# A change to a kernel

A Trainium2 kernel in raw Bass. Each change is traced through the code before it is run; then its result is given, and at the end why.

## The inputs

From the reference program:

~~~python
D_MODEL = 1024
BATCH = 1
SEQ = 512
DEPTH = 2
GRID_W = 64
CTX_LEN = 256
EPS = 1e-6
ROPE_THETA = 10000.0
Q_BLOCK = 128
A_HEADS = 8
A_NOPE = 64
A_ROPE = 32
A_V = 64
A_QK = A_NOPE + A_ROPE
KV_LORA = 256
Q_LORA = 768
A_WIDTH = A_HEADS * A_V
B_HEADS = 4
B_DK = 64
B_DV = 128
B_KW = B_HEADS * B_DK
B_WIDTH = B_HEADS * B_DV
GATE_RANK = 16
GATE_TAU = 16.0
CHUNK = 64
C_HEADS = 16
C_HD = 64
C_WIDTH = C_HEADS * C_HD
WIN_ROWS = 8
WIN_COLS = 16
EVEN_SPLITS = (Q_LORA, KV_LORA, A_ROPE, A_WIDTH, B_KW, B_KW, B_WIDTH, 2 * GATE_RANK, B_WIDTH)
EVEN_IN = sum(EVEN_SPLITS)
ODD_IN = 4 * C_WIDTH
N_EVEN = (DEPTH + 1) // 2
N_ODD = DEPTH // 2
HEAD_DIM = 64
N_HEADS_MOBA = 8
N_HEADS_DIL = 8
N_HEADS_EVEN = N_HEADS_MOBA + N_HEADS_DIL
EVEN_WIDTH = N_HEADS_EVEN * HEAD_DIM
MOBA_BLOCK = 256
MOBA_TOPK = 3
MOBA_Q_CHUNK = 32
DIL_PAIRS = ((128, 1), (512, 4), (2048, 16))
N_HEADS_DIFF = 8
DIFF_HEAD_DIM = 64
DIFF_WIDTH = N_HEADS_DIFF * 2 * DIFF_HEAD_DIM
DIFF_Q_BLOCK = 128
def setup_inputs(seed=0):
    out = dict(first_inputs(seed))
    for name, value in second_inputs(seed + 1).items():
        if name != "x":
            out[name + "_2"] = value
    return out
def setup_inputs(seed=0):
    import zlib
    import numpy as np
    out = dict(_drawn_inputs(seed))
    spreads = {}
    factors = {'norm_g': 2.777,
     'ev_q_norm': 8.0,
     'ev_w_uq': 3.455,
     'ev_kv_norm': 8.0,
     'ev_q_gain': 8.0,
     'ev_k_gain': 8.0,
     'ev_gate_b': 6.049,
     'ev_gla_norm': 5.365,
     'od_q_gain': 8.0,
     'od_k_gain': 8.0,
     'od_rpb': 8.0,
     'even_norm_2': 7.739,
     'odd_lambda_q1_2': 7.984,
     'odd_lambda_k1_2': 5.828,
     'odd_lambda_k2_2': 5.196,
     'odd_subln_2': 3.956,
     'ffn_conv_b_2': 8.0,
     'ffn_norm_2': 3.674}
    for name, (base, spread) in spreads.items():
        noise = np.random.default_rng([zlib.crc32(name.encode()), seed]).standard_normal(out[name].shape)
        drawn = base * np.exp(spread * noise) if base else spread * noise
        out[name] = jnp.asarray(drawn.astype(out[name].dtype))
    for name, factor in factors.items():
        out[name] = (out[name] * factor).astype(out[name].dtype)
    return out
~~~

## The kernel

This version passes the check below. Parts that the changes do not touch are left out, as marked.

~~~python
import math
from contextlib import ExitStack
import numpy as np
import concourse.bass as bass
from concourse import mybir
F32 = mybir.dt.float32
F32R = mybir.dt.float32r
ACT = mybir.ActivationFunctionType
ALU = mybir.AluOpType
AX = mybir.AxisListType
D, L, C = 1024, 512, 256
N = L + C
KC = D // 128
SLOTS, TILE = 8, 1024
D_FF = 2816
FC = D_FF // 128
# ... lines 17 to 27 left out
FIRST_TILE = {}
_at = 0
for _name, _n in STREAM:
    FIRST_TILE[_name] = _at
# ... lines 32 to 35 left out
ADA_TILE = [TILES, TILES + 4, 0, 4]
# ... lines 37 to 52 left out
def program(nc, tokens, cond, weights, vec, con, gate_w, rpb, late, lam_in, out):
    ctx = ExitStack()
    with ctx:
# ... lines 56 to 60 left out
        HT = sbuf("HT", KC * N)
        WT = sbuf("WT", SLOTS * TILE)
        SB = sbuf("SB", 53184 - 2 * KC * N - SLOTS * TILE)
        PS = ctx.enter_context(nc.psum_tensor("PS", [128, 8, 512], F32))
        sems = {}
        def sem(name):
            if name not in sems:
                sems[name] = ctx.enter_context(nc.semaphore(name))
            return sems[name]
# ... lines 70 to 73 left out
        def chunked(t, at, chunks, width, parts=128):
            return t[0:parts, at:at + chunks * width].rearrange("p (c n) -> p c n", c=chunks)
        def view(at, chunks, width, parts=128):
            return chunked(SB, at, chunks, width, parts)
        def hview(at, chunks, width, parts=128):
# ... lines 79 to 82 left out
        W = chunked(WT, 0, SLOTS, TILE)
        con_at = area(NCON)
        vec_at = area(NVEC)
        MOD = SB[:, area(96):top[0]].rearrange("p (c s) -> p c s", s=2)
# ... lines 87 to 93 left out
        BIG = (top[0] + 7) // 8 * 8
# ... lines 95 to 97 left out
        def vec_(name, i=0, parts=128):
            if isinstance(i, int):
                return SB[0:parts, vec_at + VEC[name] + i:vec_at + VEC[name] + i + 1]
            return SB[0:parts, bass.ds(i + (vec_at + VEC[name]), 1)]
        IDENT = con_("ident", 128)
        def over(name, tensor, at, shape):
            return nc.alloc_sbuf_tensor_at(name, shape, F32R, offset=placed[tensor] + 4 * at)
        H_HI = over("H_HI", "SB", BIG + 15360, [128, KC, L])
        H_LO = over("H_LO", "HT", 0, [128, KC, L])
        HN_HI = over("HN_HI", "SB", BIG + 20480, [128, KC, N])
        HN_LO = over("HN_LO", "HT", 0, [128, KC, N])
        W_FIRST = over("W_FIRST", "SB", BIG + 18 * N, [128, 3, 2, TILE])
        RS0 = SB[:, BIG + 1024:BIG + 1024 + N]
        RAW = view(BIG + 2048, 11, TILE)
        W_HALF = over("W_HALF", "SB", BIG + 26624, [128, 2, 2, TILE // 2])
# ... lines 113 to 118 stand in the diff
        KH = view(BIG + GK * N, 8, N, 96)
        V1 = view(BIG + QLAT * N, 6, 512)
        GLOG = [hview(1536 * z, 6, 256) for z in range(2)]
        GVT = hview(3072, 6, 512)
        KTM = view(TMP, 6, 256)
# ... lines 124 to 129 left out
        def tiles(name, n, body):
            g0 = FIRST_TILE[name]
            head = (-g0) % SLOTS + SLOTS
# ... lines 133 to 147 left out
        ev_base = {}
# ... lines 149 to 167 left out
        def wait_projected(eng, name):
            a, d = after(name)
            if a:
                eng.wait_ge(sem("evac_act"), a)
            eng.wait_ge(sem("evac_dve"), d)
# ... lines 173 to 181 left out
        def project_pe(pe, name, n, src, k, ntok, m=128, ready=None):
            a0, d0, split = ev_base[name]
# ... lines 184 to 186 left out
                pe.wait_ge(sem("evac_dve"), d0)
# ... lines 188 to 193 left out
                        pe.wait_ge(sem("evac_dve" if s % 2 else "evac_act"), cnt + (d0 if s % 2 else a0))
                    else:
                        pe.wait_ge(sem("evac_dve"), q * 8 + (s + 1 - banks + d0))
# ... lines 197 to 203 left out
                last.then_inc(sem("tile_used"), 1)
            tiles(name, n, body)(pe)
        class Modulation:
# ... lines 207 to 210 left out
            def pe(self, pe):
                for j in range(4):
# ... lines 213 to 216 left out
                    else:
                        w = W[:, t % SLOTS, :]
                        pe.wait_ge(sem(f"w_ready{t % SLOTS}"), (t // SLOTS + 1) * 16)
# ... lines 220 to 223 left out
                    last.then_inc(sem("raw_used" if self.k < 2 else "tile_used"), 1)
            def copied(self, act):
                if self.k < 2:
                    act.wait_ge(sem("raw_used"), 4 * self.k + 4)
                else:
                    act.wait_ge(sem("tile_used"), self.t0 + 4)
                act.activation(self.row, PS[:, self.bank, :], ACT.Copy).then_inc(sem("ada_copied"), 1)
# ... lines 231 to 238 left out
            def added(self, v):
                v.wait_ge(sem("ada_turned"), self.k + 1)
                at = vec_at + VEC["ada_b"] + self.chunk
                v.tensor_tensor(MOD[:, self.chunk:self.chunk + 4, :], PS[:, self.turned_bank, 0:8].rearrange("p (c s) -> p c s", s=2),
                                SB[:, at:at + 4].unsqueeze(2).broadcast_to([128, 4, 2]), ALU.add).then_inc(sem("mod_added"), 1)
        split_at = {}
# ... lines 245 to 251 left out
        low_at = {"e2_in": 0, "up0": 24, "df_in": 24 + 2 * FC, "up1": 48 + 2 * FC}
        LATE_NORMS = {"e2_in": ("n_e2", "od_out", "even_norm", 0), "up0": ("n_f0", "e2_out", "ffn_norm", 0),
                      "df_in": ("n_df", "down0", "odd_norm", 0), "up1": ("n_f1", "df_out", "ffn_norm", 8)}
        SPARE = X[:, :, L:N]
        XSQ = [SPARE[:, 0:2, :], SPARE[:, 2:4, :]]
        XSUM = SPARE[:, 4:6, :]
# ... lines 258 to 263 left out
        def late_hi_act(act, name):
            h0 = split_at[name][0]
            prev = LATE_NORMS[name][1]
            for c in range(KC):
                act.wait_ge(sem("evac_dve"), evacuated(prev)[1] + c + 1)
                act.activation(H_HI[:, c, :], X[:, c, 0:L], ACT.Identity, bias=NIL, scale=gain_late(name, c)).then_inc(sem("h_hi"), 1)
        def late_squares_act(act, name):
            k = 8 * list(LATE_NORMS).index(name)
            for c in range(KC):
                act.wait_ge(sem("evac_dve"), evacuated(LATE_NORMS[name][1])[1] + c + 1)
# ... lines 274 to 287 stand in the diff
            pe.matmul(PS[:, 7, :], ONES, XSUM, start=True, stop=True).then_inc(sem("summed"), 1)
        def late_rs_act(act, name):
# ... lines 290 to 294 left out
        def residual_split_dve(v, name, add):
            h0 = split_at[name][0]
            for c in range(KC + 1):
                if c < KC:
                    add(c)
                if c >= 1:
                    v.wait_ge(sem("h_hi"), h0 + c)
# ... lines 302 to 325 stand in the diff
                    for k in range(max(scaled_by(t - 1) - 1, 0), scaled_by(t) - 1):
# ... lines 327 to 334 stand in the diff
                g.wait_ge(sem("w_hi"), q * 8 + (w0 + s + 1))
                g.tensor_tensor(W_SPLIT[:, s % 2, 1, :], W[:, slot, :], W_SPLIT[:, s % 2, 0, :].bitcast(F32), ALU.subtract)\
                 .then_inc(sem("w_lo"), 1)
            tiles(name, n, body)(g)
# ... lines 339 to 345 stand in the diff
            act.wait_ge(sem(f"raw_in{8 + t}"), 16)
            act.activation(W_FIRST[:, t, 0, h * 512:h * 512 + 512], RAW[:, 8 + t, h * 512:h * 512 + 512], ACT.Copy)\
               .then_inc(sem("half_hi"), 1)
        def first_lo(g, t, h):
            g.wait_ge(sem("half_hi"), 2 * t + h + 1)
            g.tensor_tensor(W_FIRST[:, t, 1, h * 512:h * 512 + 512], RAW[:, 8 + t, h * 512:h * 512 + 512],
                            W_FIRST[:, t, 0, h * 512:h * 512 + 512].bitcast(F32), ALU.subtract).then_inc(sem("half_lo"), 1)
        def first_pe(pe, t, h):
            pe.wait_ge(sem("half_lo"), 2 * t + h + 1)
            for c in range(4 * h, 4 * h + 4):
                if t == 0:
                    pe.wait_ge(sem("h_lo"), c + 1)
                hi, lo = (W_FIRST[:, t, k, c * 128:c * 128 + 128] for k in range(2))
                for b, at, end in halves(N):
                    dst = PS[:, 2 * t + b, 0:end - at]
# ... lines 361 to 364 left out
        def split_halves_act(act, name, n, take):
            g0, w0 = FIRST_TILE[name], half_at[name]
            def body(q, s, rnd, slot):
                early = name == "ev_in" and isinstance(q, int)
                if early and 8 * q + s < 3:
                    return
                act.wait_ge(sem(f"w_ready{slot}"), (rnd + 1) * 16)
                for h in range(2):
# ... lines 373 to 376 left out
                    else:
                        act.wait_ge(sem("tile_used"), q * 8 + (g0 + s))
# ... lines 379 to 386 left out
        def split_halves_pool(g, name, n):
            w0 = half_at[name]
            def body(q, s, rnd, slot):
                for h in range(2):
# ... lines 391 to 394 left out
                    g.tensor_tensor(W_HALF[:, h, 1, :], W[:, slot, h * 512:h * 512 + 512],
                                    W_HALF[:, h, 0, :].bitcast(F32), ALU.subtract).then_inc(sem("half_lo"), 1)
            tiles(name, n, body)(g)
        def project_halves_pe(pe, name, n, ntok, first=None):
            a0, d0, split = ev_base[name]
            w0 = half_at[name]
            if a0:
                pe.wait_ge(sem("evac_act"), a0)
                pe.wait_ge(sem("evac_dve"), d0)
            banks = 8 if ntok == L else 4
            def body(q, s, rnd, slot):
# ... lines 406 to 408 left out
                if not (isinstance(q, int) and 8 * q + s < banks):
                    cnt = q * 4 + ((s // 2 - 3) if banks == 8 else ((s - 4) // 2 + 1))
                    pe.wait_ge(sem("evac_dve" if s % 2 else "evac_act"), cnt + (d0 if s % 2 else a0))
                for h in range(2):
                    pe.wait_ge(sem("half_lo"), q * 16 + (2 * (w0 + s) + h + 1))
                    for c in range(4 * h, 4 * h + 4):
                        if first is not None and isinstance(q, int) and 8 * q + s == 0:
                            pe.wait_ge(sem("h_lo"), first + c + 1)
                        hi, lo = (W_HALF[:, h, k, (c % 4) * 128:(c % 4) * 128 + 128] for k in range(2))
                        for b, at, end in halves(ntok):
                            dst = PS[:, s if banks == 8 else 2 * (s % 4) + b, 0:end - at]
                            pe.matmul(dst, hi, HN_HI[:, c, at:end], start=(c == 0), stop=False)
                            pe.matmul(dst, hi, HN_LO[:, c, at:end], start=False, stop=False)
# ... lines 422 to 427 stand in the diff
            i = norm(LATE_NORMS[name][0], 0)[0]
# ... lines 429 to 443 stand in the diff
                    last = pe.matmul(PS[:, s, :], lo, H_HI[:, c, :], start=False, stop=(c == KC - 1))
                last.then_inc(sem("tile_used"), 1)
# ... lines 446 to 450 left out
        def evac_act(act, name, n, dst, ntok, m=128):
            g0 = FIRST_TILE[name]
            def body(q, s, rnd, slot):
                if s % 2 == 0:
                    act.wait_ge(sem("tile_used"), q * 8 + (g0 + s + 1))
                    act.activation(dst[:, q * 8 + s, 0:ntok], result(s, ntok, m), ACT.Copy)\
                       .then_inc(sem("evac_act"), 1)
            tiles(name, n, body)(act)
        def evac_dve(v, name, n, dst, ntok, m=128):
            g0 = FIRST_TILE[name]
            def body(q, s, rnd, slot):
                if s % 2:
                    if name == "ev_in" and isinstance(q, int) and 8 * q + s < 3:
                        v.wait_ge(sem("ev_early"), s + 1)
                    else:
                        v.wait_ge(sem("tile_used"), q * 8 + (g0 + s + 1))
                    v.tensor_copy(dst[:, q * 8 + s, 0:ntok], result(s, ntok, m)).then_inc(sem("evac_dve"), 1)
            tiles(name, n, body)(v)
        def residual_one(v, name, ntok, gate):
            g0 = FIRST_TILE[name]
            def add(t):
                v.wait_ge(sem("tile_used"), g0 + t + 1)
# ... lines 473 to 479 left out
                last.then_inc(sem("evac_dve"), 1)
# ... lines 481 to 495 left out
        def norm_act(act, name, src, sq, chunks, ntok, width, eps, rs, ready):
            i, c0 = norm(name, chunks)
            if callable(ready):
                ready(act)
            for c in range(chunks):
                if not callable(ready):
                    act.wait_ge(sem("evac_dve"), evacuated(ready)[1] + c + 1)
                act.activation(sq[:, c, 0:ntok], src[:, c, 0:ntok], ACT.Square).then_inc(sem("squared"), 1)
# ... lines 504 to 507 left out
        def norm_some_pe(pe, name, sq, some, chunks, ntok, at=0):
            i, c0 = norm(name, chunks)
            for c in some:
                pe.wait_ge(sem("squared"), c0 + c + 1)
# ... lines 512 to 517 left out
        def norm_dve(v, name, src, dst, chunks, ntok, rs, gain):
            i, c0 = norm(name, chunks)
# ... lines 520 to 531 left out
        class Projected:
            made = []
            def __init__(self, name, early):
                self.name, self.early, self.k = name, early, len(Projected.made)
                Projected.made.append(name)
                self.g0, self.w0, self.low0 = FIRST_TILE[name], split_at[name][1], low_at[name]
                self.h0 = split_at[name][0]
                self.i = norm(LATE_NORMS[name][0], 0)[0]
                self.prev = LATE_NORMS[name][1]
                self.d0 = after(self.prev)[1]
# ... lines 542 to 544 left out
                self.CS = SB[:, BIG + 14336:BIG + 14336 + L]
                self.SN = SB[:, BIG + 14848:BIG + 14848 + L]
                self.RC = STAT[:, 56:60]
            def value_bank(self, half, tb):
# ... lines 549 to 557 stand in the diff
                                             start=True, stop=True)
                        last.then_inc(sem("col_summed"), 1)
                    if t == 5:
                        pe.wait_ge(sem("rc_log"), self.k + 1)
                    pe.wait_ge(sem("w_low"), self.low0 + t + 1)
                    hi, lo = (W_SPLIT[:, t % 2, k, :] for k in range(2))
                    if t < 16:
                        if t < 6:
                            pe.wait_ge(sem("evac_dve"), self.d0 - 7 + t)
# ... lines 567 to 574 stand in the diff
                            pe.matmul(dst, whi, H_LO[:, c, :], start=False, stop=False)
                            last = pe.matmul(dst, wlo, H_HI[:, c, :], start=False, stop=(c == KC - 1))
                        last.then_inc(sem("tile_used"), 1)
                    else:
                        half, pair = (t - 16) // 4, (t - 16) % 4
                        for c in range(2):
                            for tb in range(4):
                                if pair == 0 and c == 0:
                                    if half == 0:
                                        pe.wait_ge(sem("qk_raw"), self.raw0 + 13 + tb)
                                    elif tb < 2:
                                        pe.wait_ge(sem("qk_raw"), self.raw0 + 11 + tb)
                                    else:
                                        pe.wait_ge(sem("qk_sin"), self.turn0 + 13 + tb)
                                dst = PS[:, self.value_bank(half, tb), :]
                                hhi, hlo = (x[:, 2 * pair + c, tb * 128:tb * 128 + 128] for x in (H_HI, H_LO))
                                first, end = pair == 0 and c == 0, pair == 3 and c == 1
                                pe.matmul(dst, hhi, hi[:, c * 512:c * 512 + 512], start=first, stop=False)
                                pe.matmul(dst, hhi, lo[:, c * 512:c * 512 + 512], start=False, stop=False)
                                last = pe.matmul(dst, hlo, hi[:, c * 512:c * 512 + 512], start=False, stop=end)
                                if end and tb < 3:
                                    last.then_inc(sem("v_ready"), 1)
                        last.then_inc(sem("tile_used"), 1)
                    if 4 <= t < 20:
                        r = t - 4
                        pe.wait_ge(sem("qk_raw"), self.raw0 + r + 1)
                        if r < 2:
                            pe.wait_ge(sem("rs_log"), self.i + 1)
                        else:
# ... lines 604 to 627 stand in the diff
                        act.activation(QKE[:, k, :], PS[:, k % 6, :], ACT.Copy).then_inc(sem("qk_raw"), 1)
                    if k in (19, 23):
                        half = (k - 16) // 4
                        act.wait_ge(sem("rc_ready"), self.k + 1)
                        for tb in range(4):
                            if tb < 3:
                                act.wait_ge(sem("v_ready"), 6 * self.k + 3 * half + tb + 1)
                            else:
                                act.wait_ge(sem("tile_used"), self.g0 + k + 1)
                            act.activation(VTE[:, tb, half * 512:half * 512 + 512], PS[:, self.value_bank(half, tb), :], ACT.Identity,
# ... lines 638 to 644 stand in the diff
                v.wait_ge(sem("qk_raw"), self.raw0 + r + 1)
                if r >= 2:
                    v.wait_ge(sem("qk_done"), self.turn0 + r - 1)
                v.tensor_tensor(self.T1[:, r % 2, :], x, self.CS, ALU.mult).then_inc(sem("qk_cos"), 1)
                v.wait_ge(sem("qk_turned"), self.turn0 + r + 1)
                v.tensor_tensor(self.T2[:, r % 2, :], PS[:, 6 + r % 2, :], self.SN, ALU.mult).then_inc(sem("qk_sin"), 1)
                v.wait_ge(sem("qk_cos"), self.turn0 + r + 1)
# ... lines 652 to 666 stand in the diff
                        v.tensor_tensor(pieces(self.SN), pieces(std[2]), XRS, ALU.mult).then_inc(sem("tables"), 1)
                        v.wait_ge(sem("tables"), 2 * self.k + 2)
# ... lines 669 to 676 left out
        class Latent:
# ... lines 678 to 698 left out
            def tile(self, pe, i):
                bank = 2 * (i % 2)
                if i < 8:
                    t = self.uq + i
                    pe.wait_ge(sem(f"w_ready{t % SLOTS}"), (t // SLOTS + 1) * 16)
# ... lines 704 to 718 left out
                    last.then_inc(sem("tile_used"), 1)
# ... lines 720 to 722 left out
                if u == 0:
                    pe.wait_ge(sem(f"w_ready{t % SLOTS}"), (t // SLOTS + 1) * 16)
# ... lines 725 to 734 left out
                last.then_inc(sem("tile_used" if u == 3 else "k_projected"), 1)
            def k_projected(self, eng, j):
                if j % 4 == 3:
                    eng.wait_ge(sem("tile_used"), self.ukv + j // 4 + 1)
# ... lines 739 to 771 left out
                last.then_inc(sem("tile_used" if b == 5 else "v_projected"), 1)
# ... lines 773 to 857 left out
                        act.wait_ge(sem("tile_used"), self.uq + i + 1)
# ... lines 859 to 884 left out
                                act.wait_ge(sem("tile_used"), self.ukv + 3)
# ... lines 886 to 932 left out
        class Window:
# ... lines 934 to 968 left out
                    eng.wait_ge(sem("evac_dve"), self.d0 + u // 2 + 1)
# ... lines 970 to 973 left out
                    eng.wait_ge(sem("evac_dve"), self.vd0 + k // 2 + 1)
# ... lines 975 to 980 left out
                    eng.wait_ge(sem("tile_used"), self.g0 + u + 1)
            def value_done(self, eng, k):
                if k % 6 == 5:
                    eng.wait_ge(sem("tile_used"), self.g0 + 24 + 4 * (k // 6) + 4)
# ... lines 985 to 994 left out
            def out_pe(self, pe):
                for t in range(8):
                    if t >= 4:
                        pe.wait_ge(sem("evac_dve"), self.d_ev + t - 3)
                    for h in range(2):
                        pe.wait_ge(sem("half_lo"), 2 * (self.gate0 + t) + h + 1)
                        for c in range(4 * h, 4 * h + 4):
# ... lines 1002 to 1004 left out
                            for b, at, end in halves(N):
                                dst = PS[:, 2 * (t % 4) + b, 0:end - at]
# ... lines 1007 to 1009 left out
                        last.then_inc(sem("tile_used" if h else "half_used"), 1)
            def norm_pe(self, pe):
                pe.wait_ge(sem("evac_dve"), self.d_ev + 6)
# ... lines 1013 to 1019 left out
                pe.wait_ge(sem("evac_dve"), self.d_ev + 7)
# ... lines 1021 to 1035 left out
            def unit_pe(self, pe, u):
# ... lines 1037 to 1039 left out
                    pe.wait_ge(sem("evac_dve"), self.d_ev + 8)
                if u == 8:
                    pe.wait_ge(sem("h_lo"), 2 * KC)
                for p in self.before[u]:
                    self.evacuated(pe, p)
                for h in range(2):
                    pe.wait_ge(sem("half_lo"), 2 * (self.w0 + u) - 4 + h + 1)
                    for c in range(4 * h, 4 * h + 4):
                        hi, lo = (W_HALF[:, h, k, (c % 4) * 128:(c % 4) * 128 + 128] for k in range(2))
                        for b, at, end in halves(self.tokens(u)):
                            dst = PS[:, self.banks(u)[b], 0:end - at]
# ... lines 1051 to 1053 left out
                    last.then_inc(sem("tile_used" if h else "half_used"), 1)
# ... lines 1055 to 1082 left out
                        last.then_inc(sem("tile_used" if h else "half_used"), 1)
# ... lines 1084 to 1096 left out
                    act.wait_ge(sem("tile_used"), g if t else FIRST_TILE["ev_in"] + EV_CHUNKS)
# ... lines 1098 to 1104 left out
                    act.wait_ge(sem("tile_used"), g)
                act.activation(W_HALF[:, h, 0, :], W[:, g % SLOTS, h * 512:h * 512 + 512], ACT.Copy).then_inc(sem("half_hi"), 1)
            def square_x(self, act, c):
                act.wait_ge(sem("evac_dve"), self.d_ev + c + 1)
                if c >= 2:
                    act.wait_ge(sem("od_added"), c - 1)
                act.activation(self.SQX[:, c % 2, :], X[:, c, :], ACT.Square).then_inc(sem("squared"), 1)
# ... lines 1112 to 1154 left out
            def take(self, act, u):
                self.done(act, u)
                act.activation(self.out(u), self.ps(u), ACT.Copy).then_inc(sem("evac_act"), 1)
# ... lines 1158 to 1186 left out
            def out_dve(self, v):
# ... lines 1188 to 1191 left out
                add = residual_one(v, "ev_out", N, lambda t, b: MOD[:, 16 + t, b:b + 1])
# ... lines 1193 to 1198 left out
                        v.wait_ge(sem("evac_dve"), self.d_ev + t + 1)
# ... lines 1200 to 1220 left out
                                               HN_HI[:, c - 1, L:N].bitcast(F32), ALU.add, ALU.subtract).then_inc(sem("h_lo"), 1)
# ... lines 1222 to 1224 left out
                v.wait_ge(sem("squared"), norm("n_od", 8)[1] + c + 1)
# ... lines 1226 to 1234 left out
                        v.tensor_copy(self.out(u), self.ps(u)).then_inc(sem("evac_dve"), 1)
# ... lines 1236 to 1240 left out
                    self.take_value(v, lambda o, i: v.tensor_copy(o, i), k).then_inc(sem("evac_dve"), 1)
# ... lines 1242 to 1259 left out
                eng.wait_ge(sem("evac_dve"), d)
# ... lines 1261 to 1625 left out
        QKE, VTE = view(BIG, 16, L), view(BIG + 8192, 4, D)
# ... lines 1627 to 1648 left out
        G = view(BIG, FC, L)
# ... lines 1650 to 1668 left out
        def _(sp):
# ... lines 1670 to 1675 left out
            for s in range(SLOTS):
                sp.dma_start(W[:, s, :], weights[s]).then_inc(sem(f"w_ready{s}"), 16)
            for k in range(9, 11):
                sp.dma_start(RAW[:, k, :], weights[TILES + k]).then_inc(sem(f"raw_in{k}"), 16)
            for s in range(SLOTS):
                sp.wait_ge(sem("tile_used"), s + 1)
                sp.dma_start(W[:, s, :], weights[SLOTS + s]).then_inc(sem(f"w_ready{s}"), 16)
                if s == 1:
                    sp.dma_start(SB[:, con_at:con_at + NCON], con).then_inc(sem("con_in"), 16)
                    sp.dma_start(GWB, gate_w).then_inc(sem("con_in"), 16)
            def weights_until(r0, r1):
                with sp.Fori(r0, r1) as r:
                    for s in range(SLOTS):
                        sp.wait_ge(sem("tile_used"), r * SLOTS + (s + 1 - SLOTS))
                        sp.dma_start(W[:, s, :], weights[r * SLOTS + s]).then_inc(sem(f"w_ready{s}"), 16)
# ... lines 1691 to 1700 left out
            sp.wait_ge(sem("tile_used"), FIRST_TILE["od_v"] + 8)
# ... lines 1702 to 1714 left out
            for g in range(TILES // SLOTS * SLOTS, TILES):
                sp.wait_ge(sem("tile_used"), g + 1 - SLOTS)
                sp.dma_start(W[:, g % SLOTS, :], weights[g]).then_inc(sem(f"w_ready{g % SLOTS}"), 16)
# ... lines 1718 to 1722 left out
        def _(g):
# ... lines 1724 to 1731 left out
                g.memset(EPSV[:, at:at + 1], value).then_inc(sem("ones_set"), 1)
            split_halves_pool(g, "ev_in", EV_CHUNKS)
# ... lines 1734 to 1744 stand in the diff
            pe.wait_ge(sem("cond_silu"), 1)
            pe.wait_ge(sem("vec_in"), 16)
# ... lines 1747 to 1780 left out
            pe.wait_ge(sem("evac_dve"), after("ev_in")[1] - 1)
# ... lines 1782 to 1866 left out
            att_od.pe(pe)
            att_od.wait(pe)
# ... lines 1869 to 1880 stand in the diff
                        last = pe.matmul(PS[:, n, :], lo, G_HI[:, s % 2, :], start=False, stop=end)
                        if end and n < 7:
                            last.then_inc(sem("down_done"), 1)
                    last.then_inc(sem("tile_used"), 1)
                tiles(f"down{l}", FC, body)(pe)
# ... lines 1886 to 1899 left out
            pe.wait_ge(sem("evac_dve"), evacuated("down1")[1] + 2)
            norm_pe(pe, "n_fin", H5, KC, L)
        @block.scalar
        def _(act):
# ... lines 1904 to 1908 left out
            for c in range(KC):
                if c % 2 == 0:
                    act.wait_ge(sem(f"x_in{c // 2}"), 16)
                act.activation(H[:, c, :], X[:, c, :], ACT.Square).then_inc(sem("squared"), 1)
# ... lines 1913 to 1917 left out
            def modulated(c):
# ... lines 1919 to 1924 left out
                act.activation(HN_HI[:, c, :], H[:, c, :], ACT.Copy).then_inc(sem("h_hi"), 1)
# ... lines 1926 to 1943 left out
                        act.wait_ge(sem("tile_used"), q * 8 + (FIRST_TILE["ev_in"] + s + 1))
# ... lines 1945 to 2002 left out
            def ffn_act(l):
                def body(q, s):
                    act.wait_ge(sem("evac_dve"), q * 8 + (ev_base[f"up{l}"][1] + s + 1))
                    if not (isinstance(q, int) and 8 * q + s < 4):
                        act.wait_ge(sem("acted"), q * 4 + ((s - 4) // 2 + 1 + FC * l))
                    if isinstance(q, int):
# ... lines 2009 to 2012 left out
                    if s % 2:
                        act.wait_ge(sem("conved"), q * 8 + (44 * l + s))
# ... lines 2015 to 2020 stand in the diff
                    act.wait_ge(sem("acted"), q * 8 + (FC * l + s + 1))
                    act.activation(G_HI[:, s % 2, :], G[:, q * 8 + s, :], ACT.Copy).then_inc(sem("g_hi"), 1)
                tiles(f"down{l}", FC, down)(act)
# ... lines 2024 to 2035 left out
        def _(v):
# ... lines 2037 to 2042 left out
            for n, (a, b) in enumerate([(0, 1), (2, 3), (0, 2), (4, 5), (0, 4), (6, 7), (0, 6)]):
                v.wait_ge(sem("squared"), b + 1)
                if n:
                    v.wait_ge(sem("sq_added"), n)
                v.tensor_tensor(H[:, a, :], H[:, a, :], H[:, b, :], ALU.add).then_inc(sem("sq_added"), 1)
            v.wait_ge(sem("rs_ready"), 1)
            for part in range(2):
# ... lines 2050 to 2056 left out
                for c in range(4 * part, 4 * part + 5):
# ... lines 2058 to 2061 left out
                    if c > 4 * part:
                        v.wait_ge(sem("h_hi"), c)
                        v.tensor_tensor(HN_LO[:, c - 1, :], H[:, c - 1, :], HN_HI[:, c - 1, :].bitcast(F32), ALU.subtract)\
                         .then_inc(sem("h_lo"), 1)
# ... lines 2066 to 2076 left out
            for u in range(9):
                v.wait_ge(sem("gla_turn"), u + 1)
                dst = GVT[:, u, :] if u < 6 else KTM[:, 2 * (u - 6):2 * (u - 6) + 2, :].rearrange("p b n -> p (b n)")
# ... lines 2080 to 2145 left out
            def ffn_dve(l):
                name = f"up{l}"
                g0, d0, w0 = FIRST_TILE[name], ev_base[name][1], split_at[name][1]
                def conv(q, s):
                    if isinstance(q, int):
# ... lines 2151 to 2155 left out
                    v.scalar_tensor_tensor(a[:, 1:L], u[:, 0:L - 1], w1, a[:, 1:L], ALU.mult, ALU.add)\
                     .then_inc(sem("conv_mid"), 1)
                    v.wait_ge(sem("conv_mid"), q * 8 + (44 * l + s + 1))
                    v.scalar_tensor_tensor(a[:, 2:L], u[:, 0:L - 2], w0, a[:, 2:L], ALU.mult, ALU.add)\
                     .then_inc(sem("conved"), 1)
                    if s % 2:
# ... lines 2162 to 2167 stand in the diff
                        v.wait_ge(sem("conved"), q * 8 + (44 * l + s - 1))
# ... lines 2169 to 2180 stand in the diff
                        conv(*behind(q, s, 3))
                    else:
                        for k in range(scaled_by(t - 1), scaled_by(t)):
# ... lines 2184 to 2186 left out
                tiles(name, 2 * FC, body)(v)
                for t in range(2 * FC - 2, 2 * FC + 1):
# ... lines 2189 to 2198 stand in the diff
                    if n < 7:
                        v.wait_ge(sem("down_done"), 7 * l + n + 1)
                    else:
                        v.wait_ge(sem("tile_used"), FIRST_TILE[f"down{l}"] + FC)
# ... lines 2203 to 2209 stand in the diff
            att_e.dve(v)
# ... lines 2211 to 2216 stand in the diff
            P2 = LAMS.rearrange("p (k d) -> p k d", k=4)
            chain.link(v.tensor_tensor(P2[:, 0:2, :], P2[:, 0:2, :], P2[:, 2:4, :], ALU.mult))
            v.tensor_reduce(STAT[:, 26:28], P2[:, 0:2, :], AX.X, ALU.add).then_inc(sem("lam_dots"), 1)
            v.wait_ge(sem("lam_exp"), 1)
            chain.link(v.tensor_tensor(NLAM, STAT[:, 29:30], STAT[:, 28:29], ALU.subtract))
            chain.link(v.tensor_scalar(NLAM, NLAM, LAMBDA_INIT, None, ALU.subtract))
            qkv_df.heads(v)
            att_df.dve(v)
# ... lines 2225 to 2230 stand in the diff
            norm_dve(v, "n_fin", X, H5, KC, L, RS[:, 0:L], gain_vec("final_norm"))
def _constants():
# ... lines 2233 to 2267 left out
    at = 0
# ... lines 2269 to 2279 left out
def kernel(**inputs):
# ... lines 2281 to 2291 left out
    at = np.cumsum([0, 768, 256, 32, 512, 256, 256, 512, 32, 512])
# ... lines 2293 to 2299 left out
    for k, part_at in enumerate(ADA):
        first = ADA_TILE[k] if k < 4 else FIRST_TILE["ada1"] + 4 * (k - 4) if k < 10 else FIRST_TILE["ada2"] + 4 * (k - 10)
# ... lines 2302 to 2306 left out
    dst = weights[FIRST_TILE["ukv"]:FIRST_TILE["ukv"] + 3].reshape(3, 128, 2, 512)
# ... lines 2308 to 2324 left out
    for l in range(2):
        up = a["ffn_w_up_2"][l].reshape(D, 2, FC, 128).transpose(0, 2, 1, 3).reshape(D, 2 * D_FF)
# ... lines 2327 to 2380 left out
~~~

## The check

Each version is built for the chip and then run in the instruction-level simulator with its race detector on. The run must end, and the outputs must be finite and agree with the reference within bounds. A version can fail by a data race, a semaphore race, a deadlock, NaN or inf, wrong values, a read of memory that it has not written, or a refusal by the build. The simulator fills memory that was never written with NaN and refuses most reads of bytes that still belong to an earlier tile. The race detector takes semaphore waits and drains, with what follows from them, as order. Queue order serves between TensorE's matmuls and transposes, except in the row-tile case below; on another engine it does not order a compute instruction's write after an earlier compute instruction's read, whatever the distance. It also counts as data races, when nothing orders them, two engines on one PSUM bank and 32-partition quadrant, reads included; two matmuls from different row tiles of one tiling mode into one bank and quadrant; and two Pool instructions in which different Q7 cores both read or both write the same 16 partitions, the cores being counted from each operand's start partition. A wait on an engine's compute instruction covers its earlier compute instructions. Most reads of SBUF or PSUM bytes last written under another tensor's name are refused, padding included.

## Change 1, to the kernel above

~~~diff
--- before.py
+++ after.py
@@ -113,6 +113,9 @@
         G_HI = over("G_HI", "HT", KC * L, [128, 2, L])
         G_LO = over("G_LO", "HT", KC * L + 2 * L, [128, 2, L])
         W_SPLIT = over("W_SPLIT", "SB", BIG + 19456, [128, 2, 2, TILE])
+        W_EARLY = over("W_EARLY", "SB", BIG + 4096, [128, 2, 2, TILE])
+        def split_of(t):
+            return W_EARLY[:, t] if t < 2 else W_SPLIT[:, t % 2]
         PROJ = view(BIG, EV_CHUNKS, N)
         TMP = BIG + EV_CHUNKS * N
         QH = hview(0, 8, N, 96)
@@ -274,14 +277,14 @@
                 if c >= 2:
                     act.wait_ge(sem("sq_taken"), k + c - 1)
                 act.activation(XSQ[c % 2], pieces(X[:, c, 0:L]), ACT.Square).then_inc(sem("squared"), 1)
-        def late_sum_pool(g, name):
+        def late_sum_dve(v, name):
             k = 8 * list(LATE_NORMS).index(name)
             c0 = norm(LATE_NORMS[name][0], 0)[1]
             for c in range(1, KC):
-                g.wait_ge(sem("squared"), c0 + c + 1)
+                v.wait_ge(sem("squared"), c0 + c + 1)
                 if c > 1:
-                    g.wait_ge(sem("sq_taken"), k + c)
-                g.tensor_tensor(XSUM, XSQ[0] if c == 1 else XSUM, XSQ[c % 2], ALU.add).then_inc(sem("sq_taken"), 2 if c == 1 else 1)
+                    v.wait_ge(sem("sq_taken"), k + c)
+                v.tensor_tensor(XSUM, XSQ[0] if c == 1 else XSUM, XSQ[c % 2], ALU.add).then_inc(sem("sq_taken"), 2 if c == 1 else 1)
         def late_sum_pe(pe, name):
             pe.wait_ge(sem("sq_taken"), 8 * list(LATE_NORMS).index(name) + 8)
             pe.wait_ge(sem("evac_dve"), after(LATE_NORMS[name][1])[1])
@@ -302,24 +305,25 @@
                     v.scalar_tensor_tensor(H_LO[:, c - 1, :], X[:, c - 1, 0:L], gain_late(name, c - 1), H_HI[:, c - 1, :].bitcast(F32),
                                            ALU.mult, ALU.subtract).then_inc(sem("h_lo"), 1)
         def scaled_by(t):
-            return max(0, min(t - 1, 2 * (t - 3)))
+            return max(0, min(t - 1, 2 * (t - 4)))
         def behind(q, s, k):
             return (q if s >= k else q - 1), (s - k) % 8
         def split_w_act(act, name, take, before=None):
             g0, (h0, w0, n) = FIRST_TILE[name], split_at[name]
             def body(q, s, rnd, slot):
                 t = 8 * q + s if isinstance(q, int) else None
-                if t == 2:
+                if t == 0:
+                    before(act)
+                if t == 4:
                     late_hi_act(act, name)
                     late_squares_act(act, name)
+                act.wait_ge(sem(f"w_ready{slot}"), (rnd + 1) * 16)
+                if t is None or t >= 4:
+                    act.wait_ge(sem("tile_used"), q * 8 + (g0 + s - 1))
+                dst = W_SPLIT[:, s % 2] if t is None else split_of(t)
+                act.activation(dst[:, 0, :], W[:, slot, :], ACT.Copy).then_inc(sem("w_hi"), 1)
                 if t == 4:
                     late_rs_act(act, name)
-                act.wait_ge(sem(f"w_ready{slot}"), (rnd + 1) * 16)
-                if t is None or t >= 2:
-                    act.wait_ge(sem("tile_used"), q * 8 + (g0 + s - 1))
-                elif t == 0:
-                    before(act)
-                act.activation(W_SPLIT[:, s % 2, 0, :], W[:, slot, :], ACT.Copy).then_inc(sem("w_hi"), 1)
                 if take and t is None:
                     take(*behind(q, s, 3))
                 elif take:
@@ -327,8 +331,18 @@
                         take(k // 8, k % 8)
             tiles(name, n, body)(act)
             if take:
-                for t in range(n - 3, n):
-                    take(t // 8, t % 8)
+                take((n - 3) // 8, (n - 3) % 8)
+                for k in range(2):
+                    down_split(act, name, k)
+                    take((n - 2 + k) // 8, (n - 2 + k) % 8)
+        def down_split(act, name, k):
+            l = int(name[2])
+            at = FIRST_TILE[f"down{l}"] + k
+            act.wait_ge(sem("acted"), FC * l + k + 1)
+            act.activation(G_HI[:, k, :], G[:, k, :], ACT.Copy).then_inc(sem("g_hi"), 1)
+            act.wait_ge(sem(f"w_ready{at % SLOTS}"), (at // SLOTS + 1) * 16)
+            act.wait_ge(sem("tile_used"), at - 1)
+            act.activation(W_SPLIT[:, k, 0, :], W[:, at % SLOTS, :], ACT.Copy).then_inc(sem("w_hi"), 1)
         def split_w_pool(g, name):
             h0, w0, n = split_at[name]
             def body(q, s, rnd, slot):
@@ -339,7 +353,7 @@
         def low_w_dve(v, name, t, slot):
             w0 = split_at[name][1]
             v.wait_ge(sem("w_hi"), w0 + t + 1)
-            v.tensor_tensor(W_SPLIT[:, t % 2, 1, :], W[:, slot, :], W_SPLIT[:, t % 2, 0, :].bitcast(F32), ALU.subtract)\
+            v.tensor_tensor(split_of(t)[:, 1, :], W[:, slot, :], split_of(t)[:, 0, :].bitcast(F32), ALU.subtract)\
              .then_inc(sem("w_low"), 1)
         half_at = {"ev_in": 0, "ev_out": EV_CHUNKS, "od_q": EV_CHUNKS + 8}
         def first_hi(act, t, h):
@@ -422,6 +436,24 @@
                             last = pe.matmul(dst, lo, HN_HI[:, c, at:end], start=False, stop=(c == KC - 1))
                     last.then_inc(sem("tile_used" if h else "half_used"), 1)
             tiles(name, n, body)(pe)
+        def first_two_pe(pe, name, banks_free):
+            h0, low0 = split_at[name][0], low_at[name]
+            pe.wait_ge(sem("w_low"), low0 + 2)
+            for k in range(KC + 1):
+                for t in range(2):
+                    c = k - t
+                    if not 0 <= c < KC:
+                        continue
+                    if c == 0:
+                        pe.wait_ge(sem("evac_dve"), banks_free + t + 1)
+                    if t == 0:
+                        pe.wait_ge(sem("h_lo"), h0 + c + 1)
+                    hi, lo = (W_EARLY[:, t, x, c * 128:c * 128 + 128] for x in range(2))
+                    pe.matmul(PS[:, t, :], hi, H_HI[:, c, :], start=(c == 0), stop=False)
+                    pe.matmul(PS[:, t, :], hi, H_LO[:, c, :], start=False, stop=False)
+                    last = pe.matmul(PS[:, t, :], lo, H_HI[:, c, :], start=False, stop=(c == KC - 1))
+                    if c == KC - 1:
+                        last.then_inc(sem("tile_used"), 1)
         def project_split_pe(pe, name):
             a0, d0, split = ev_base[name]
             h0, w0, n = split_at[name]
@@ -429,15 +461,17 @@
             pe.wait_ge(sem("evac_act"), a0)
             def body(q, s, rnd, slot):
                 t = 8 * q + s if isinstance(q, int) else None
-                if t == 3:
+                if t == 0:
+                    first_two_pe(pe, name, d0 - 8)
+                if t is not None and t < 2:
+                    return
+                if t == 4:
                     late_sum_pe(pe, name)
                 pe.wait_ge(sem("w_low"), q * 8 + (low_at[name] + s + 1))
                 pe.wait_ge(sem("evac_dve"), q * 8 + (s - 7 + d0))
                 if t == 7:
                     pe.wait_ge(sem("rs_log"), i + 1)
                 for c in range(KC):
-                    if isinstance(q, int) and 8 * q + s == 0:
-                        pe.wait_ge(sem("h_lo"), h0 + c + 1)
                     hi, lo = (W_SPLIT[:, s % 2, k, c * 128:c * 128 + 128] for k in range(2))
                     pe.matmul(PS[:, s, :], hi, H_HI[:, c, :], start=(c == 0), stop=False)
                     pe.matmul(PS[:, s, :], hi, H_LO[:, c, :], start=False, stop=False)
@@ -549,9 +583,9 @@
                 return tb + 4 * half
             def pe(self, pe):
                 pe.wait_ge(sem("evac_act"), after(self.prev)[0])
-                for t in range(24):
-                    slot = (self.g0 + t) % SLOTS
-                    if t == 3:
+                first_two_pe(pe, self.name, self.d0 - 8)
+                for t in range(2, 24):
+                    if t == 4:
                         late_sum_pe(pe, self.name)
                         for tb in range(4):
                             last = pe.matmul(PS[:, 5, tb:tb + 1], XSUM[:, tb // 2, (tb % 2) * 128:(tb % 2) * 128 + 128], ONES[:, 0:1],
@@ -567,8 +601,6 @@
                         else:
                             pe.wait_ge(sem("qk_raw"), self.raw0 + t - 5)
                         for c in range(KC):
-                            if t == 0:
-                                pe.wait_ge(sem("h_lo"), self.h0 + c + 1)
                             whi, wlo = hi[:, c * 128:c * 128 + 128], lo[:, c * 128:c * 128 + 128]
                             dst = PS[:, t % 6, :]
                             pe.matmul(dst, whi, H_HI[:, c, :], start=(c == 0), stop=False)
@@ -604,24 +636,33 @@
                             pe.wait_ge(sem("qk_sin"), self.turn0 + r - 1)
                         pe.matmul(PS[:, 6 + r % 2, :], std[0], QKE[:, r, :], start=True, stop=True).then_inc(sem("qk_turned"), 1)
             def act(self, act, before=None):
+                if before:
+                    before(act)
                 for t in range(26):
-                    if t == (1 if self.early else 2):
+                    if t == (3 if self.early else 4):
                         late_hi_act(act, self.name)
-                    if t == 2:
+                    if t == 4:
                         late_squares_act(act, self.name)
+                    if t < 24:
+                        act.wait_ge(sem(f"w_ready{(self.g0 + t) % SLOTS}"), ((self.g0 + t) // SLOTS + 1) * 16)
+                        if t >= 4:
+                            act.wait_ge(sem("tile_used"), self.g0 + t - 1)
+                        elif self.early and t >= 2:
+                            act.wait_ge(sem("tile_used"), self.g0 + t - 3)
+                        act.activation(split_of(t)[:, 0, :], W[:, (self.g0 + t) % SLOTS, :], ACT.Copy).then_inc(sem("w_hi"), 1)
                     if t == 4:
                         late_rs_act(act, self.name)
+                    if t == 5:
                         act.wait_ge(sem("col_summed"), self.k + 1)
                         act.activation(self.RC, PS[:, 5, 0:4], ACT.Ln, bias=EPSV[:, 0:1], scale=1.0 / D).then_inc(sem("rc_log"), 1)
                         act.wait_ge(sem("rc_log"), self.k + 1)
                         act.activation(self.RC, self.RC, ACT.Exp, scale=-0.5).then_inc(sem("rc_ready"), 1)
-                    if t < 24:
-                        act.wait_ge(sem(f"w_ready{(self.g0 + t) % SLOTS}"), ((self.g0 + t) // SLOTS + 1) * 16)
-                        if t >= 2 or self.early:
-                            act.wait_ge(sem("tile_used"), self.g0 + t - 1)
-                        elif t == 0:
-                            before(act)
-                        act.activation(W_SPLIT[:, t % 2, 0, :], W[:, (self.g0 + t) % SLOTS, :], ACT.Copy).then_inc(sem("w_hi"), 1)
+                    if t < 4:
+                        continue
+                    if t == 4:
+                        for k in range(2):
+                            act.wait_ge(sem("tile_used"), self.g0 + k + 1)
+                            act.activation(QKE[:, k, :], PS[:, k % 6, :], ACT.Copy).then_inc(sem("qk_raw"), 1)
                     k = t - 2
                     if 0 <= k < 16:
                         act.wait_ge(sem("tile_used"), self.g0 + k + 1)
@@ -638,7 +679,7 @@
                                            bias=NIL, scale=self.RC[:, tb:tb + 1]).then_inc(sem("v_out"), 1)
             def low(self, v, t):
                 v.wait_ge(sem("w_hi"), self.w0 + t + 1)
-                v.tensor_tensor(W_SPLIT[:, t % 2, 1, :], W[:, (self.g0 + t) % SLOTS, :], W_SPLIT[:, t % 2, 0, :].bitcast(F32), ALU.subtract)\
+                v.tensor_tensor(split_of(t)[:, 1, :], W[:, (self.g0 + t) % SLOTS, :], split_of(t)[:, 0, :].bitcast(F32), ALU.subtract)\
                  .then_inc(sem("w_low"), 1)
             def turned(self, v, r):
                 x = QKE[:, r, :]
@@ -652,15 +693,15 @@
                 v.wait_ge(sem("qk_sin"), self.turn0 + r + 1)
                 v.tensor_tensor(x, self.T1[:, r % 2, :], self.T2[:, r % 2, :], ALU.add).then_inc(sem("qk_done"), 1)
             def dve(self, v, add):
-                self.low(v, 0)
-                if not self.early:
-                    self.low(v, 1)
+                for t in range(3 if self.early else 4):
+                    self.low(v, t)
                 residual_split_dve(v, self.name, add)
                 if self.early:
-                    self.low(v, 1)
-                for t in range(2, 24):
+                    self.low(v, 3)
+                late_sum_dve(v, self.name)
+                for t in range(4, 24):
                     self.low(v, t)
-                    if t == 4:
+                    if t == 5:
                         v.wait_ge(sem("rs_ready"), self.i + 1)
                         v.wait_ge(sem("late_in"), 32)
                         v.tensor_tensor(pieces(self.CS), pieces(std[1]), XRS, ALU.mult).then_inc(sem("tables"), 1)
@@ -1734,11 +1775,7 @@
             g.wait_ge(sem("con_in"), 32)
             latent.pool(g)
             window.pool(g)
-            late_sum_pool(g, "e2_in")
-            late_sum_pool(g, "up0")
             split_w_pool(g, "down0")
-            late_sum_pool(g, "df_in")
-            late_sum_pool(g, "up1")
             split_w_pool(g, "down1")
         @block.tensor
         def _(pe):
@@ -1869,12 +1906,14 @@
             project_pe(pe, "od_out", 8, QO, KC, L)
             def ffn_pe(l):
                 project_split_pe(pe, f"up{l}")
-                wait_projected(pe, f"up{l}")
+                d0 = ev_base[f"up{l}"][1]
                 def body(q, s, rnd, slot):
                     first, end = (isinstance(q, int) and 8 * q + s == k for k in (0, FC - 1))
                     pe.wait_ge(sem("w_lo"), q * 8 + (lo_at[f"down{l}"] + s + 1))
                     pe.wait_ge(sem("g_lo"), q * 8 + (FC * l + s + 1))
-                    for n in range(8):
+                    for n in [4, 5, 6, 7, 0, 1, 2, 3] if first else range(8):
+                        if first:
+                            pe.wait_ge(sem("evac_dve"), d0 + 36 + (n + 4) % 8 + 1)
                         hi, lo = (W_SPLIT[:, s % 2, k, n * 128:n * 128 + 128] for k in range(2))
                         pe.matmul(PS[:, n, :], hi, G_HI[:, s % 2, :], start=first, stop=False)
                         pe.matmul(PS[:, n, :], hi, G_LO[:, s % 2, :], start=False, stop=False)
@@ -2015,6 +2054,8 @@
                         act.activation(SG[:, (s // 2) % 2, :], ACC[:, (s - 1) % 4, :], ACT.Silu).then_inc(sem("gate_silu"), 1)
                 split_w_act(act, f"up{l}", body, att_df.wait if l else att_e.wait)
                 def down(q, s, rnd, slot):
+                    if isinstance(q, int) and 8 * q + s < 2:
+                        return
                     act.wait_ge(sem(f"w_ready{slot}"), (rnd + 1) * 16)
                     act.wait_ge(sem("tile_used"), q * 8 + (FIRST_TILE[f"down{l}"] + s - 1))
                     act.activation(W_SPLIT[:, s % 2, 0, :], W[:, slot, :], ACT.Copy).then_inc(sem("w_hi"), 1)
@@ -2162,6 +2203,10 @@
                         v.wait_ge(sem("conved"), q * 8 + (44 * l + s + 1))
                         v.wait_ge(sem("gate_silu"), q * 4 + (FC * l + s // 2 + 1))
                         v.tensor_tensor(G[:, q * 4 + s // 2, :], a, SG[:, (s // 2) % 2, :], ALU.mult).then_inc(sem("acted"), 1)
+                def low_g(q, s):
+                    v.wait_ge(sem("g_hi"), q * 8 + (FC * l + s + 1))
+                    v.tensor_tensor(G_LO[:, s % 2, :], G[:, q * 8 + s, :], G_HI[:, s % 2, :].bitcast(F32), ALU.subtract)\
+                     .then_inc(sem("g_lo"), 1)
                 def scaled(q, s):
                     v.wait_ge(sem("tile_used"), q * 8 + (g0 + s + 1))
                     if not (isinstance(q, int) and 8 * q + s < 2):
@@ -2169,12 +2214,12 @@
                     v.tensor_tensor(pieces(UT[:, s % 2, :]), pieces(PS[:, s, :]), XRS, ALU.mult).then_inc(sem("evac_dve"), 1)
                 def body(q, s, rnd, slot):
                     t = 8 * q + s if isinstance(q, int) else None
-                    if t is not None and t < 2:
+                    if t is not None and t < 4:
                         return
                     v.wait_ge(sem("w_hi"), q * 8 + (w0 + s + 1))
                     v.tensor_tensor(W_SPLIT[:, s % 2, 1, :], W[:, slot, :], W_SPLIT[:, s % 2, 0, :].bitcast(F32), ALU.subtract)\
                      .then_inc(sem("w_low"), 1)
-                    if t == 4:
+                    if t == 5:
                         v.wait_ge(sem("rs_ready"), norm(LATE_NORMS[name][0], 0)[0] + 1)
                     if t is None:
                         scaled(*behind(q, s, 2))
@@ -2189,10 +2234,11 @@
                     if t < 2 * FC:
                         scaled(t // 8, t % 8)
                     conv((t - 1) // 8, (t - 1) % 8)
+                    if t < 2 * FC:
+                        low_g(0, t - 2 * FC + 2)
                 def low(q, s, rnd, slot):
-                    v.wait_ge(sem("g_hi"), q * 8 + (FC * l + s + 1))
-                    v.tensor_tensor(G_LO[:, s % 2, :], G[:, q * 8 + s, :], G_HI[:, s % 2, :].bitcast(F32), ALU.subtract)\
-                     .then_inc(sem("g_lo"), 1)
+                    if not (isinstance(q, int) and 8 * q + s < 2):
+                        low_g(q, s)
                 tiles(f"down{l}", FC, low)(v)
             def down_one(l):
                 def add(n):
@@ -2203,7 +2249,7 @@
                     v.tensor_tensor(X[:, n, 0:L], PS[:, n, :], X[:, n, 0:L], ALU.add).then_inc(sem("evac_dve"), 1)
                 return add
             def low_first(name):
-                for t in range(2):
+                for t in range(4):
                     low_w_dve(v, name, t, (FIRST_TILE[name] + t) % SLOTS)
             qkv_e2.dve(v, residual_one(v, "od_out", L, lambda t, b: MOD[:, 40 + t, 0:1]))
             qkv_e2.heads(v)
@@ -2211,6 +2257,7 @@
             att_e.wait(v)
             low_first("up0")
             residual_split_dve(v, "up0", residual_one(v, "e2_out", L, None))
+            late_sum_dve(v, "up0")
             ffn_dve(0)
             qkv_df.dve(v, down_one(0))
             v.wait_ge(sem("lam_in"), 16)
@@ -2225,6 +2272,7 @@
             att_df.wait(v)
             low_first("up1")
             residual_split_dve(v, "up1", residual_one(v, "df_out", L, None))
+            late_sum_dve(v, "up1")
             ffn_dve(1)
             for n in range(8):
                 down_one(1)(n)
~~~

### Trace

1. Inventory, in diff order.
- `W_EARLY`, a new F32R alias at BIG+4096, 4096 words; `split_of` picks it for tiles 0 and 1.
- `late_sum_pool` becomes `late_sum_dve` (XSUM, XSQ, `sq_taken`).
- `scaled_by` shifts by one tile.
- `split_w_act` calls `before` at t=0, late work at t=4, and gains `down_split` at its tail.
- `low_w_dve` and `Projected.low` go through `split_of`.
- New `first_two_pe` interleaves tiles 0 and 1 in banks 0 and 1; both PE loops use it.
- `Projected.act` and `.dve` are reordered; rc work moves to t=5.
- Pool sums are dropped.
- Down tile 0 gets a rotated bank order with per-bank `evac_dve` waits.
- Down tiles 0 and 1 are split early (`g_hi`, `g_lo`, `w_hi`).
- `low_first` does four tiles, and `late_sum_dve` calls are added.

2. Bytes of `W_EARLY`. It covers BIG+4096 to BIG+8192. `QKE` is BIG to BIG+8192, so chunks 8..15 overlap; `G` chunks 8..15 overlap; `VTE` (BIG+8192), CS/SN (BIG+14336), H_HI (BIG+15360) and W_SPLIT (BIG+19456) do not. Half 0 is written by ACT, half 1 by DVE, all 1024 columns, and PE waits `low0 + 2` before reading, so no unwritten byte is read under that name. QKE chunk 8 is rewritten at ACT t=10, after `tile_used` for tiles 0 and 1. G chunk 8 is written far later. Both later owners write their chunks whole.

3. Does `df_in` overwrite G while down0 still needs it? Here `before` is None, so t=0 waits only `w_ready`. The slot of tile g0 was reloaded after tile g0-8, down tile 14, which waited on `g_lo` for chunks 0..14. `W_EARLY[:, 0]` is chunks 8..11. For t=1 the load follows down tile 15, covering chunk 15, the last of 12..15. `g_lo` follows `g_hi`, so ACT's own reads are ordered too. Closed without relying on ACT queue order.

4. W_SPLIT for the early phase: t=2 waits `g0 + t - 3` = g0-1, so down tile 20 (slot 0) is used; t=3 waits g0, so tile 21 (slot 1). Right parities. DVE does `low` 0..2 before the residual, matching ACT, which starts `late_hi_act` at t=3; DVE then does low(3), produced right after `late_hi_act`. No cycle.

5. The non-early order: ACT splits 0..3 after `before`, then late_hi, then squares. Square c=2 waits `sq_taken` k+1. DVE reaches `late_sum_dve` after the residual, whose `h_hi` waits are all met before the squares. c=1 adds 2, so c=2's wait k+2 holds and c=7 ends at k+8, the count PE wants. XSQ[1] is rewritten at c=3 after k+2, which is after its read at c=1. XSUM's older PE readers are behind ACT's earlier `summed` and `col_summed` waits.

6. PE and ACT at t=4. PE finishes tiles 2 and 3 (w_low 4), then the sum in bank 7 after all eight residual evacuations. ACT split 4 needs tile 2 used, then `late_rs_act`. In `Projected`, PE's column sums in bank 5 precede tile 5, which waits `rc_log`. ACT t=5 splits tile 5 needing tile 3, then does rc. QKE 0,1 are taken at t=4 and then k=2, so `qk_raw` keeps its order; PE r=0 after tile 4 waits `qk_raw` 1, produced without needing tile 5. The DVE lines that place `turned` are left out; tables now come at t=5, which fits any use no earlier than that.

7. `first_two_pe`: `banks_free` = d0-8, so bank 0 waits d0-7 and bank 1 d0-6, the evacuations of those banks. Accumulation groups sit in different banks, so the Trainium skill's PSUM page, where a start clears bits over one bank, leaves them independent. `h_lo` is waited at each c by t=0, and t=1 trails by one. `tile_used` rises for tile 0 (k=7) then tile 1 (k=8).

8. `scaled_by`: t=4 gives 0, 5 gives 2, 6 gives 4, 7 gives 6, 8 gives 7. DVE waits `rs_ready` at t=5. Takes run 0; 1,2; 3,4; 5, which at t=8 equals t-3, the steady rule. At t=6 scaled(2) needs conv(0), done after take(0) at ACT t=5; conv(1) needs take(1), after split 6, which only needs tile 4. PE tile 8 needs one evacuation. No loop of waits.

9. Tail of up (n=44): ACT take(41), down_split(0), take(42), down_split(1), take(43). DVE: scaled 42, conv 41, low_g 0; scaled 43, conv 42, low_g 1; conv 43. low_g 0 needs `g_hi`, issued before `down_split`'s weight waits. Its wait `at - 1` means up tile 42 used, the last reader of W_SPLIT[0]; k=1 means tile 43, whose `w_low` was made in DVE's main loop. take(42) needs scaled(42), already past; take(43) needs scaled(43), issued before conv(42). `w_hi` runs 44, then down 0, 1. G_HI and G_LO are the top 2048 words of HT, clear of H_LO's 4096.

10. Down tile 0 banks: n=4 waits d0+37, chunk 36 in bank 4; n=7 waits d0+40; n=0 d0+41, chunk 40; n=3 d0+44, chunk 43. Each bank waits its last reader, so no PSUM collision between DVE and PE. Later tiles use `range(8)`, keeping `down_done` order.

11. The remaining question is whether a source of od_out, e2_out or df_out lies in BIG+4096..8192, since ACT writes `W_EARLY` after only `before(act)`. QO's address and the attention outputs are left out, as is the body of `wait`. In the even and diff phases that range is QKE's upper eight chunks; nothing printed places an output there.

12. Operands: ACT and DVE write F32R SBUF views as they did for W_SPLIT, with VectorE taking two SBUF inputs from partition 0. `slot`, removed from `Projected.pe`, has no printed user. Every traced wait has a prior producer. The riskiest new access is the ACT write of `W_EARLY` over G, closed by the `w_ready` chain through `tile_used` and `g_lo`. Forecast: a pass, with the unseen output addresses as the main doubt.

Verdict before the run: it passes the check (chance of passing: 77 in 100).

### Result

The version passed the check. It also gave the right result on a Trainium2 chip.

## Why change 1 passed

A near version deadlocked:

~~~text
DeadlockException: Deadlock detected!
simulate(): machine quiescent with 38 timeline(s) still parked — deadlock:
  core 0 I-14807: parked on SemWait { wait: SyncWait { sync_type: semaphore, id: 125, ant_name: Some("tile_used"), wait_mode: sem_ge_imm, wait_value: Some(219), wait_reg: None }, receive_overhead_ns: 8 }
  core 0 I-18339: parked on SemWait { wait: SyncWait { sync_type: semaphore, id: 142, ant_name: Some("w_hi"), wait_mode: sem_ge_imm, wait_value: Some(93), wait_reg: None }, receive_overhead_ns: 7 }
[cut]
~~~

From that version to this one:

~~~diff
--- before.py
+++ after.py
@@ -646,6 +646,8 @@
                     if t < 24:
                         act.wait_ge(sem(f"w_ready{(self.g0 + t) % SLOTS}"), ((self.g0 + t) // SLOTS + 1) * 16)
-                        if t >= 4 or self.early and t >= 2:
+                        if t >= 4:
                             act.wait_ge(sem("tile_used"), self.g0 + t - 1)
+                        elif self.early and t >= 2:
+                            act.wait_ge(sem("tile_used"), self.g0 + t - 3)
                         act.activation(split_of(t)[:, 0, :], W[:, (self.g0 + t) % SLOTS, :], ACT.Copy).then_inc(sem("w_hi"), 1)
                     if t == 4:
~~~

The place most easily broken is the early `Projected` start, for `df_in`. ACT now splits tile 2 before `late_hi_act`, which runs at t=3. PE begins with `first_two_pe`, which ends tile 0 only after `pe.wait_ge(sem("h_lo"), h0 + c + 1)` for all eight chunks. Those come from DVE's residual split, which follows `self.low(v, t)` for t = 0..2 and waits `h_hi`.

The near version made ACT at t=2 wait `tile_used` at `self.g0 + t - 1` = g0+1, so for the new tile 0. That closes a ring: ACT waits for PE, PE for `h_lo`, DVE for the third `w_hi`, which ACT has not issued. The message fits. `w_hi` 93 is w0+3, with w0 = 24+44+22 = 90 if the earlier splits count in that order. `tile_used` 219 is then likely g0+1 with g0 = 218.

This version waits `self.g0 + t - 3`: g0-1 at t=2 and g0 at t=3, the last two down tiles (20 and 21). They are the last readers of W_SPLIT[0] and W_SPLIT[1], because tiles 0 and 1 now use `W_EARLY`. So the wait still covers the overwrite and asks nothing of the new projection. The rule, that a wait must not need work queued behind it, comes from the code and the message.

The trace in hindsight. Step 4 decided it: it put the two waits at g0-1 and g0, tied them to down tiles 20 and 21, and checked that DVE's order makes no cycle. It did not spell out the ring through `h_lo` that the near version shows.



Step 11 rested on left-out lines, the addresses of the attention outputs and the body of `wait`. Step 6 left the calls of `turned` open, and step 8's link from conv(0) to take(0) leans partly on unprinted lines. The pass settles these doubts for the simulator, and the separate chip run gave the right result.

To carry over. When a split is moved ahead of the work that feeds the next matmuls, recount each buffer-reuse wait: it should name the buffer's last old reader, and not a tile whose inputs the same engine issues only afterwards.
